# A change to a kernel

A Trainium2 kernel in raw Bass. Each change is traced through the code before it is run; then its result is given, and at the end why.

## The inputs

From the reference program:

~~~python
D_MODEL = 2048
BATCH = 1
SEQ = 256
DEPTH = 1
HEAD_DIM = 128
D_MIX = D_MODEL
GLA_HEADS = D_MIX // 2 // HEAD_DIM
GLA_DK = HEAD_DIM // 2
GLA_DV = HEAD_DIM
GLA_RANK = 16
GLA_TAU = 16.0
GLA_CHUNK = 64
FOX_HEADS = D_MIX // 4 // HEAD_DIM
FOX_BLOCK = 128
MEM_HEADS = 4
MEM_TOKENS = 256
N_OUT_HEADS = GLA_HEADS + FOX_HEADS + MEM_HEADS
D_FF = 4 * D_MODEL
EPS = 1e-6
N_MEM = 256
NSA_HEADS = 16
NSA_GROUPS = 4
NSA_HPG = NSA_HEADS // NSA_GROUPS
HEAD_DIM_2 = 64
NSA_WIDTH = NSA_HEADS * HEAD_DIM_2
KV_WIDTH = NSA_GROUPS * HEAD_DIM_2
CMP_LEN = 32
CMP_STRIDE = 16
CMP_HID = 2 * HEAD_DIM_2
SEL_BLK = 64
SEL_TOPN = 16
WIN = 512
Q_BLK = 128
FORCE_SCORE = 1e4
POOL_WINDOWS = (2, 4, 8, 16)
POOL_GROUPS = 4
POOL_WIDTH = D_MODEL // 2
POOL_GW = POOL_WIDTH // POOL_GROUPS
REL_BUCKETS = 32
REL_MAX_DIST = 2048
X_HEADS = 4
X_HEAD_DIM = 128
X_WIDTH = X_HEADS * X_HEAD_DIM
D_FF_2 = -(-8 * D_MODEL // (3 * 256)) * 256
_drawn_inputs = setup_inputs
def setup_inputs(seed=0):
    out = dict(first_inputs(seed))
    for name, value in second_inputs(seed + 1).items():
        if name != "x":
            out[name + "_2"] = value
    return out
def setup_inputs(seed=0):
    import zlib
    import numpy as np
    out = dict(_drawn_inputs(seed))
    spreads = {}
    factors = {'fox_q_norm_g': 8.0,
     'fox_k_norm_g': 8.0,
     'mem_norm_g': 6.809,
     'mem_q_norm_g': 8.0,
     'mem_k_norm_g': 8.0,
     'out_norm_g': 4.692,
     'mlp_norm_g': 2.924,
     'ln_ffn_post_2': 12.813,
     'cmp_pe_2': 16.68,
     'rel_bias_2': 7.553,
     'ln_mix_pre_2': 8.0,
     'ln_mix_post_2': 8.0,
     'ln_x_pre_2': 8.0,
     'ln_x_post_2': 8.0,
     'ln_mem_2': 8.0,
     'ln_ffn_pre_2': 3.119,
     'pool_scale_2': 8.0}
    for name, (base, spread) in spreads.items():
        noise = np.random.default_rng([zlib.crc32(name.encode()), seed]).standard_normal(out[name].shape)
        drawn = base * np.exp(spread * noise) if base else spread * noise
        out[name] = __import__('jax').numpy.asarray(drawn.astype(out[name].dtype))
    for name, factor in factors.items():
        out[name] = (out[name] * factor).astype(out[name].dtype)
    return out
~~~

## The kernel

This version passes the check below. Parts that the changes do not touch are left out, as marked.

~~~python
from contextlib import ExitStack
import numpy as np
import concourse.bass as bass
from concourse import mybir
F32 = mybir.dt.float32
F32R = mybir.dt.float32r
U32 = mybir.dt.uint32
BF16 = mybir.dt.bfloat16
ACT = mybir.ActivationFunctionType
ALU = mybir.AluOpType
AX = mybir.AxisListType.X
P = 128
S = 256
SB = S // P
D = 2048
KB = D // P
NT = 512
# ... lines 18 to 79 left out
C_MASK = C_PART + 8
# ... lines 81 to 83 left out
def hybrid_blocks_kernel(nc, a, c_base, c_bands, out):
    es = ExitStack()
    with es:
# ... lines 87 to 96 left out
        def sem(name):
            return es.enter_context(nc.semaphore(name))
        raw = sb("raw", [P, SLOTS, CK, NT])
        whi = sb("whi", [P, 4, 2, NT], F32R)
        wlo = sb("wlo", [P, 4, 2, NT], F32R)
# ... lines 102 to 117 left out
        ybuf = sb("ybuf", [P, SB, D], at=proj_at)
# ... lines 119 to 123 left out
        post_gain = sb("post_gain", [P, D], at=proj_at + 16384)
        gained = sb("gained", [P, SB, D], at=spots["mix"])
        whi_last = sb("whi_last", [P, 4, 2, NT], F32R, at=spots["xhi"])
        wlo_last = sb("wlo_last", [P, 4, 2, NT], F32R, at=spots["xlo"])
# ... lines 128 to 131 left out
        uhi2 = sb("uhi2", [P, 4, S], F32R, at=proj_at + 32768)
        ulo2 = sb("ulo2", [P, 4, S], F32R, at=proj_at + 36864)
# ... lines 134 to 154 left out
        pt = sb("pt", [P, 8, 2, P], at=wa + 16384)
# ... lines 156 to 205 left out
        junk2 = sb("junk2", [P, SB * NT], at=base_at + 4 * C_MASK)
# ... lines 207 to 209 left out
        ident = base[:, C_ID:C_ID + P]
        blkmask = base[:, C_BLK:C_BLK + 8]
        ps_a = es.enter_context(nc.psum_tensor("ps_a", [P, 4 * NT], F32))
        ps_b = es.enter_context(nc.psum_tensor("ps_b", [P, 4 * NT], F32))
# ... lines 214 to 219 stand in the diff
            return bank(n)[:, 0:cols].rearrange("p (n s) -> p s n", s=2)
        def streams(v):
            return v.rearrange("p (s n) -> p s n", s=2)
        gates = proj2[:, :, NGL:NU]
        w_loaded = [sem(f"w_loaded{i}") for i in range(SLOTS)]
        cw1_loaded = [sem(f"cw1_loaded{i}") for i in range(2)]
        band_loaded, wpool_loaded = sem("band_loaded"), sem("wpool_loaded")
        hi_done, lo_done, pe_half, evicted = sem("hi_done"), sem("lo_done"), sem("pe_half"), sem("evicted")
        ld = {n: sem(f"ld_{n}") for n in ("ident", "gains", "base", "gw2", "bias", "cmp", "gain", "first", "second")}
        gain_sb, table_in = sem("gain_sb"), sem("table_in")
        feature_squared, feature_summed = sem("feature_squared"), sem("feature_summed")
        first_flat = sem("first_flat")
        flat_hi, flat_lo = sem("flat_hi"), sem("flat_lo")
        flat_loaded = [[sem(f"{n}_flat{j}") for j in range(4)] for n in ("mem", "x")] + [[sem("mem2_flat")] * 4]
        tail_sb, tail_ps = sem("tail_turning"), sem("tail_turned")
        n_sq, n_var, n_std, n_rstd = sem("norm_sq"), sem("norm_var"), sem("norm_std"), sem("norm_rstd")
        t_ps, t_y, t_hi, t_lo = sem("t_ps"), sem("t_y"), sem("t_hi"), sem("t_lo")
        dve_order, act_order = sem("dve_order"), sem("act_order")
        post_sq, post_var, post_std, post_done = sem("post_sq"), sem("post_var"), sem("post_std"), sem("post_done")
        a_tps, a_tsb = sem("att_tps"), sem("att_tsb")
        a_log, a_max, a_exp, a_pps, a_psb, a_o = (
            sem(n) for n in ("att_logits", "att_max", "att_exp", "att_pps", "att_psb", "att_o"))
        gla = {n: sem("gla_" + n) for n in ("turned", "gates", "logs", "d", "e", "q", "k", "zero",
# ... lines 243 to 245 left out
        hn = {n: sem("headnorm_" + n) for n in ("sq", "var", "std", "rstd", "rows")}
        hd = {n: sem("heads_" + n) for n in ("rows", "rowed", "logits", "max", "exp", "turned", "pt", "out", "copied", "sq", "rstd",
                                             "over", "mixed")}
        o_ps, o_hi, o_lo = sem("o_turned"), sem("o_hi"), sem("o_lo")
        u_row_done, u_tps, u_hi, u_lo, d_add = sem("u_row"), sem("u_tps"), sem("u_hi"), sem("u_lo"), sem("down_added")
        row_tile, row_taken = sem("row_tile"), sem("row_taken")
        ns = {n: sem("nsa_" + n) for n in ("dup", "tk", "xpe", "zero", "t2", "t2s", "hid", "gelu", "hidt", "hidr", "kv", "kvs", "t1", "t1s",
                                           "log", "sub", "exp", "gate", "p", "pps", "psb", "oc", "cmp", "yps", "ysb", "pool",
# ... lines 254 to 260 stand in the diff
        at_c, at_q, at_t = 0, 0, 0
        q_after = []
        for name, tiles, chunks in (("memkv", 2, 4), ("in1", 2, 4), ("in1b", T1 - 1, 4), ("wout", 4, 4),
                                    ("mlp", 16, 8), ("in2", T2 - 1, 4), ("tail2", 1, 1), ("in2b", 1, 4), ("br", 8, 2),
                                    ("mixo", 4, 4), ("xk", 1, 4), ("xq", 1, 4), ("xv", 1, 4), ("xo", 4, 1), ("ffn", 11, 12)):
# ... lines 266 to 287 left out
        def _(sp):
            def load(c, src, dst=None, i=None, chunks=0):
                more = 0 if i is None else i
                if c >= SLOTS:
                    sp.wait_ge(lo_done, q_after[c - SLOTS] + more * (2 * chunks))
                d = raw[:, c % SLOTS] if dst is None else dst
                sp.dma_start(d, src).then_inc(w_loaded[c % SLOTS], 16)
# ... lines 295 to 313 left out
            def turned_memory(j):
                sp.dma_start(mem_t[:, 4 * j:4 * j + 4], a["mem_t"][:, 4 * j:4 * j + 4]).then_inc(flat_loaded[0][j], 16)
            sp.dma_start(mem_t[:, 0:2], a["mem_t"][:, 0:2]).then_inc(first_flat, 16)
            sp.dma_start(raw[:, 0, 0:2], rows(w1["memkv"], 0, 2 * P, 0)).then_inc(ld["first"], 16)
            sp.dma_start(mem_t[:, 2:4], a["mem_t"][:, 2:4]).then_inc(flat_loaded[0][0], 16)
            load(0, rows(w1["memkv"], 2 * P, 2 * P, 0), raw[:, 0, 2:4])
            turned_memory(1)
            sp.dma_start(raw[:, 1, 0:2], rows(w1["memkv"], 4 * P, 2 * P, 0)).then_inc(ld["second"], 16)
# ... lines 322 to 353 left out
            sp.wait_ge(pe_half, seg["in2"][1] + 4)
            for kv in range(2):
                sp.dma_start(cw1[kv][:], a["cmp_w1_2"][0, kv].rearrange("(l p) n -> p l n", p=P)).then_inc(cw1_loaded[kv], 16)
            linear("in2", 2, 6)
            sp.wait_ge(ns["hid"], 1)
            sp.dma_start(band[:].rearrange("p b w s -> p (b w s)"), c_bands).then_inc(band_loaded, 16)
# ... lines 360 to 378 left out
            def ffn_in(c, g, i=None):
                for n, w in enumerate((a["w_gate_2"][0], a["w_up_2"][0])):
                    for k in range(4):
                        cols = slice(g * NT, (g + 1) * NT) if i is None else bass.ds(i * NT + g * NT, NT)
# ... lines 383 to 387 left out
            ffn_in(c0 + 8, 1)
            with sp.Fori(0, ng - 2) as i:
                mlp_down(c0 + 16, 0, wd, i, 12)
                ffn_in(c0 + 20, 2, i)
# ... lines 392 to 401 stand in the diff
        s_psq, s_pvar, s_pstd, s_prstd = (small[:, 88 + 2 * n:90 + 2 * n] for n in range(4))
        s_diag = small[:, 16:32]
        s_max, s_sum, s_co, s_neg = small[:, 64:72], small[:, 72:80], small[:, 80:88], small[:, 240:248]
        s_hss, s_hstd, s_hrstd = small[:, 96:128], small[:, 128:160], small[:, 160:192]
# ... lines 406 to 409 left out
        O_PARTS = (slice(8, 12), slice(0, 8), slice(12, 16))
# ... lines 411 to 415 left out
        def branch_part(t, r, b):
            c = r * S if b else 2 * S + r * P
            return slice(c, c + (S if b else P))
# ... lines 419 to 432 left out
        norm_loaded = [None] + [sem(f"{n}_loaded") for n in ("x", "mem2")]
        QUADS = {}
        at = 0
        for name, kb in (("n3", 16), ("n4", 16), ("y1", 16), ("n5", 16), ("n6", 16)):
# ... lines 437 to 459 left out
        def _(act):
            order = [0]
            def link(ins):
                order[0] += 1
                ins.then_inc(act_order, 1)
                act.wait_ge(act_order, order[0])
# ... lines 466 to 471 left out
            def hi(q, i=None, halves=0, chunk=None, kn_=None, cols=NT):
# ... lines 473 to 483 left out
                if kn_ is None:
                    return copy(whi[:, q % 4, :, 0:cols], raw[:, c % SLOTS, 2 * j:2 * j + 2, 0:cols]).then_inc(hi_done, 1)
# ... lines 486 to 495 left out
            def post_squares(t, q_end):
                act.wait_ge(pe_half, q_end)
                if post_tile[0]:
                    act.wait_ge(post_sq, SB * post_tile[0])
                for b in range(SB):
                    nc.scalar.activation(junk2[:, b * NT:(b + 1) * NT], bank(2 * (t % 2) + b), ACT.Square,
                                               accum_out=s_pp[:, 4 * b + post_tile[0] % 4:4 * b + post_tile[0] % 4 + 1]
                                               ).then_inc(post_sq, 1)
# ... lines 504 to 539 left out
            def square_sums(n):
# ... lines 541 to 548 left out
                to = junk_mix if n < 4 else junk3
# ... lines 550 to 597 left out
            def load_post_gain(name):
                act.dma_start(post_gain[:], a[name][0:1, :].to_broadcast([P, D])).then_inc(ld["gain"], 16)
# ... lines 600 to 640 left out
            def exps(ps, half_):
                act.wait_ge(a_max, half_ + 1)
                for y in range(4 * half_, 4 * half_ + 4):
                    ins = nc.scalar.activation(pr[:, y], ps[:, y * S:(y + 1) * S], ACT.Exp, bias=s_neg[:, y:y + 1],
                                               accum_out=s_sum[:, y:y + 1])
                ins.then_inc(a_exp, 1)
            def probs(ps):
# ... lines 648 to 681 left out
            def head_squares(j, b):
# ... lines 683 to 685 left out
                for hh in range(4):
                    y = HEADS[j] + 4 * b + hh
                    ins = nc.scalar.activation(junk_q[:, 4 * b + hh], head_columns(j, b, hh), ACT.Square, scale=s_rstd[:, b:b + 1],
                                               accum_out=s_hss[:, y:y + 1])
# ... lines 690 to 849 left out
            def up_hi(g, i=None, base_=0, to=None, ps=None):
                more = 0 if i is None else i
                act.wait_ge(u_tps, base_ + g + 1 + more)
                to = (uhi if base_ else muhi) if to is None else to
                ps = ps_b[:, 1024:2048] if ps is None else ps
# ... lines 855 to 870 left out
            k0 = 16 + 16 * (ng - 2)
# ... lines 872 to 894 left out
            def sparse(n):
# ... lines 896 to 904 left out
                if n == 32:
                    act.wait_ge(ns["zero"], 1)
                    act.wait_ge(ns["hid"], 1)
                    for kv in range(2):
                        r = slice(kv * HD2, kv * HD2 + NSA_G * N_CMP)
                        nc.scalar.activation(hidt[r], bank(6)[r, 0:P], ACT.Gelu_apprx_tanh).then_inc(ns["gelu"], 1)
# ... lines 911 to 939 left out
                if x is not None:
                    act.wait_ge(nb["pt"], 2 * x + 1)
# ... lines 942 to 944 left out
            def branch_split(g):
# ... lines 946 to 952 left out
                copy(xhi[:, 2 * g:2 * g + 2], src).then_inc(nb["hi"], 1)
# ... lines 954 to 1028 left out
            def gate_hi(k):
# ... lines 1030 to 1032 left out
                copy(whi[:, q % 4], raw[:, c % SLOTS, 2 * (k % 2):2 * (k % 2) + 2]).then_inc(hi_done, 1)
            def values_hi(k):
                act.wait_ge(a_o, 1 + k)
                copy(xhi[:, 2 * k:2 * k + 2], bank(4 + k).rearrange("p (k n) -> p k n", n=S)).then_inc(xa["hi"], 1)
            def row_squares_of(b, t):
                if b:
                    act.wait_ge(pe_half, qx_ + 2 * t + 2)
                else:
                    act.wait_ge(row_tile, t + 1)
                if 4 * b + t:
                    act.wait_ge(post_sq, 8 + 4 * b + t)
                nc.scalar.activation(junk2[:, b * NT:(b + 1) * NT], bank(4 * b + t), ACT.Square,
                                     accum_out=s_pp[:, 4 * b + t:4 * b + t + 1]).then_inc(post_sq, 1)
# ... lines 1046 to 1093 left out
            def gate_rows(g, i=None):
# ... lines 1095 to 1101 left out
                for b in range(SB):
                    nc.scalar.activation(streams(g_row[:, b]), columns(b), ACT.Silu, scale=s_rstd[:, b:b + 1]).then_inc(silu_done, 1)
# ... lines 1104 to 1112 left out
            with act.Fori(0, ng - 2) as i:
                for k in range(24):
                    hi(q0 + 32 + k, i=i, halves=24, chunk=c0 + 16 + k // 2)
# ... lines 1116 to 1118 left out
            k0 = 32 + 24 * (ng - 2)
            def last_hi(k):
                q, c = q0 + k0 + 8 + k, c0 + (k0 + 8 + k) // 2
                act.wait_ge(w_loaded[c % SLOTS], 16 * (loads_before(c) + 1))
                act.wait_ge(pe_half, q0 + k0 if k < 4 else q - 7)
                to = whi_last[:, k] if k < 4 else whi[:, q % 4]
                copy(to, raw[:, c % SLOTS, 2 * (k % 2):2 * (k % 2) + 2]).then_inc(hi_done, 1)
            for k in range(8):
                hi(q0 + k0 + k, chunk=c0 + (k0 + k) // 2)
            last_hi(0)
            up_hi(ng - 1, base_=gbase, to=uhi2, ps=ps_a[:, 0:1024])
            for k in range(1, 8):
# ... lines 1131 to 1143 stand in the diff
        def _(pool):
            def load_rows(n, rows_, src):
                for j in range(4):
                    c = slice(j * NT, (j + 1) * NT)
                    pool.dma_start(rows_[:, :, c], a[src][0].rearrange("(b p) d -> p b d", p=P)[:, :, c]).then_inc(norm_loaded[n], 16)
            def load_flat(n, src):
                for j in range(4):
                    c = slice(4 * j, 4 * j + 4)
# ... lines 1152 to 1220 left out
        def _(dve):
            order = [0]
            V = nc.vector
            def link(ins):
                order[0] += 1
                ins.then_inc(dve_order, 1)
                dve.wait_ge(dve_order, order[0])
            def lo(q, i=None, halves=0, chunk=None, kn_=None, cols=NT):
# ... lines 1229 to 1231 left out
                if kn_ is None:
                    return V.tensor_tensor(wlo[:, q % 4, :, 0:cols], raw[:, c % SLOTS, 2 * j:2 * j + 2, 0:cols],
                                           whi[:, q % 4, :, 0:cols].bitcast(F32), ALU.subtract).then_inc(lo_done, 1)
                n = kn_ * KB // 2
                return V.tensor_tensor(wlo[:, q % 4].rearrange("p k n -> p (k n)")[:, 0:n],
                                       raw[:, c % SLOTS].rearrange("p k n -> p (k n)")[:, j * n:(j + 1) * n],
                                       whi[:, q % 4].rearrange("p k n -> p (k n)")[:, 0:n].bitcast(F32),
                                       ALU.subtract).then_inc(lo_done, 1)
# ... lines 1240 to 1292 left out
            def tail(nth, name, n, before, proj, c1, ahead=None):
# ... lines 1294 to 1302 left out
                V.tensor_copy(stage_t[0:n, 0, 0:S], bank(2 * (t0 % 2))[0:n, 0:S]).then_inc(tail_sb, 1)
# ... lines 1304 to 1307 left out
            def row_scale(n):
                dve.wait_ge(n_sq, n + 1)
                V.tensor_scalar(s_var, s_sq, 1.0 / D, EPS, ALU.mult, ALU.add).then_inc(n_var, 1)
# ... lines 1311 to 1317 left out
            def turned_rows(quads, j, gain):
                t0 = QUADS[quads][0]
                for k in range(2 * j, 2 * j + 2):
# ... lines 1321 to 1324 left out
                    ps = bank(4 + (t0 + k + 2) % 4)
# ... lines 1326 to 1373 left out
            def post_gained(n):
                def evict(t, tile):
                    dve.wait_ge(ld["gain"], 16 * (n + 1))
                    for b in range(SB):
                        dve.wait_ge(post_sq, SB * (4 * n + t) + b + 1)
# ... lines 1379 to 1425 left out
            for j in range(4):
                some("memkv", 12 + j, 13 + j)
                flat_pair(1, j)
                if j == 0:
                    dve.wait_ge(n_sq, 1)
                    V.tensor_scalar(s_var, bank(4)[:, 0:SB], 1.0 / D, EPS, ALU.mult, ALU.add).then_inc(n_var, 1)
# ... lines 1432 to 1437 left out
            def products(x, y, width, out_, blocks=range(SB)):
                for b in blocks:
                    for hh in range(512 // width):
                        c = slice(hh * width, (hh + 1) * width)
                        ins = V.tensor_tensor_reduce(squares[:, b, c], x[:, b, c], y[:, b, c], 1.0, 0.0, ALU.mult, ALU.add,
                                                     accum_out=out_[:, b * (512 // width) + hh:b * (512 // width) + hh + 1])
# ... lines 1444 to 1446 left out
            def head_norm(c):
                V.tensor_scalar(s_hss[:, c], s_hss[:, c], 1.0 / HD, EPS, ALU.mult, ALU.add).then_inc(hn["var"], 1)
# ... lines 1449 to 1481 left out
            def head_maxima(m, to):
# ... lines 1483 to 1487 left out
                if m <= 2:
                    for y in range(first, first + 4):
                        b = y % 2
                        keys = S if b else P
                        ins = V.tensor_tensor_reduce(to[:, y, 0:keys], head_ps(y)[:, 0:keys],
                                                     base[:, C_CAUSAL + b * S:C_CAUSAL + b * S + keys], 1.0, 3 * NEG, ALU.add, ALU.max,
                                                     accum_out=s_max[:, y:y + 1])
# ... lines 1495 to 1505 left out
            def head_var(c):
# ... lines 1507 to 1509 left out
                V.tensor_scalar(ss, ss, 1.0 / HD, EPS, ALU.mult, ALU.add).then_inc(hn["var"], 1)
# ... lines 1511 to 1521 left out
            def gla_sparse(n):
# ... lines 1523 to 1530 left out
                if n == 4:
                    dve.wait_ge(n_sq, 2)
                    V.tensor_scalar(s_var, s_sq, 1.0 / D, EPS, ALU.mult, ALU.add).then_inc(n_var, 1)
# ... lines 1534 to 1543 left out
                if n == 21:
                    dve.wait_ge(gla["turned"], GAPS_TURNED)
                    V.tensor_copy(gat[:], bank(4)[0:GLA_RANK, 0:S]).then_inc(gla["gates"], 1)
                    V.tensor_scalar(fct[:, 0], bank(5)[0:FOX_ROWS, 0:S], fbias[:, 0:1], None, ALU.add).then_inc(gla["gates"], 1)
# ... lines 1548 to 1582 left out
                if n == 37:
# ... lines 1584 to 1592 left out
                    V.scalar_tensor_tensor(fc_parts[:, 0], fct[:, 2], third, fct[:, 0], ALU.mult, ALU.add).then_inc(gla["gates"], 1)
# ... lines 1594 to 1646 left out
            for n in range(-2, 98):
                name, k, cols = in1_slot(n)
                lo(seg[name][1] + k, chunk=seg[name][0] + k // 2, cols=cols)
# ... lines 1650 to 1661 left out
            def maxima(ps):
                dve.wait_ge(a_log, 1)
                for half_ in range(2):
                    c = slice(4 * half_, 4 * half_ + 4)
# ... lines 1666 to 1673 stand in the diff
                    for b in range(SB):
                        d = streams(dst[:, b, t * NT:(t + 1) * NT])
                        ins = V.tensor_tensor(d, d, columns(2 * (tile % 2) + b), ALU.add)
                    ins.then_inc(sem_, 1)
# ... lines 1678 to 1702 left out
            def up_lo(g, i=None, base_=0, pair=None, ps=None):
# ... lines 1704 to 1706 left out
                ps = ps_b[:, 1024:2048] if ps is None else ps
# ... lines 1708 to 1710 left out
            def down_add(dst, t, q, i=None, per=16, first=False, n0=0, banks=2):
# ... lines 1712 to 1714 left out
                for b in range(SB):
                    ps = columns((banks[t % 2] if isinstance(banks, tuple) else banks + 2 * (t % 2)) + b)
# ... lines 1717 to 1739 left out
            k0 = 16 + 16 * (ng - 2)
# ... lines 1741 to 1778 left out
            def branch_maxima(x):
                for t in range(2):
                    dve.wait_ge(nb["logits"], 2 * x + t + 1)
                    for r in range(2):
                        for b in range(SB):
                            y = branch_row(x, t, r, b)
                            ins = V.tensor_tensor_reduce(branch_prob(t, r, b), branch_logits(t, r, b),
                                                         bias[:, 2 * x + t, (0 if b else P):S], 1.0, 3 * NEG, ALU.add, ALU.max,
                                                         accum_out=s_bmax[:, y:y + 1])
# ... lines 1788 to 1790 left out
            def weights(x):
# ... lines 1792 to 1799 left out
                for t in range(2):
# ... lines 1801 to 1805 left out
                    ins.then_inc(nb["scaled"], 1)
# ... lines 1807 to 1817 left out
            def sparse(n):
# ... lines 1819 to 1871 left out
                if n == 58:
                    dve.wait_ge(ns["pps"], 1)
                    V.tensor_copy(pct[:].rearrange("p b x n -> p (b x n)"), bank(5)).then_inc(ns["psb"], 1)
# ... lines 1875 to 1885 left out
                if x is not None:
# ... lines 1887 to 1889 left out
                    V.tensor_tensor(att_o[:, x], head_out_ps(), att_o[:, x], ALU.add).then_inc(nb["y"], 1)
                x = pair_at(n, 8)
                if x is not None:
                    dve.wait_ge(nb["pt"], 2 * x + 2)
# ... lines 1894 to 1900 left out
            def branch_split(g):
                dve.wait_ge(nb["hi"], g + 1)
                src = att_o[:, 2 * g:2 * g + 2] if g < 4 else yt[g // 2 - 2][:, 2 * (g % 2):2 * (g % 2) + 2]
                V.tensor_tensor(xlo[:, 2 * g:2 * g + 2], src, xhi[:, 2 * g:2 * g + 2].bitcast(F32), ALU.subtract).then_inc(nb["lo"], 1)
# ... lines 1905 to 1915 left out
            for k in range(8):
# ... lines 1917 to 1921 left out
                if k == 2:
                    dve.wait_ge(pe_half, qt_ + 2)
                    V.tensor_copy(stage_t[0:TAIL2, 0, 0:S], bank(2 * (tt % 2))[0:TAIL2, 0:S]).then_inc(tail_sb, 1)
# ... lines 1925 to 2008 left out
            for half_ in range(2):
                c = slice(4 * half_, 4 * half_ + 4)
                dve.wait_ge(a_exp, half_ + 1)
                link(V.reciprocal(s_co[:, c], s_sum[:, c]))
                for y in range(4 * half_, 4 * half_ + 4):
# ... lines 2014 to 2023 stand in the diff
                dve.wait_ge(hi_done, q + 1)
                x, low = xo_weights(q, k)
                V.tensor_tensor(low, raw[:, c % SLOTS, 2 * (k % 2):2 * (k % 2) + 2], x.bitcast(F32), ALU.subtract).then_inc(lo_done, 1)
            def values_lo(k):
                dve.wait_ge(xa["hi"], k + 1)
                V.tensor_tensor(xlo[:, 2 * k:2 * k + 2], bank(4 + k).rearrange("p (k n) -> p k n", n=S),
                                xhi[:, 2 * k:2 * k + 2].bitcast(F32), ALU.subtract).then_inc(xa["lo"], 1)
            def row_gained(b, t):
                dve.wait_ge(ld["gain"], 16 * 2)
                dve.wait_ge(post_sq, 8 + 4 * b + t + 1)
                ins = V.tensor_tensor(streams(ybuf[:, b, t * NT:(t + 1) * NT]), columns(4 * b + t),
                                      streams(post_gain[:, t * NT:(t + 1) * NT]), ALU.mult)
# ... lines 2036 to 2039 left out
            def row_norm(b):
                dve.wait_ge(post_sq, 8 + 4 * b + 4)
                link(V.reduce_sum(s_psq[:, b:b + 1], s_pp[:, 4 * b:4 * b + 4], axis=AX))
                V.tensor_scalar(s_pvar[:, b:b + 1], s_psq[:, b:b + 1], 1.0 / D, EPS, ALU.mult, ALU.add).then_inc(post_var, 1)
# ... lines 2044 to 2114 left out
            for k in range(24):
# ... lines 2116 to 2118 left out
                if k in (4, 6, 8, 10):
                    down_add(ybuf, k // 2 - 2, q0 + 32 + k - 2, first=True, banks=4)
                if k == 18:
                    up_lo(1, base_=gbase)
            with dve.Fori(1, ng - 2) as i:
                for k in range(24):
                    lo(q0 + 32 + k, i, 24, chunk=c0 + 16 + k // 2)
                    if k == 2:
                        up_rows(1, i)
                    if k in (4, 6, 8, 10):
                        t = k // 2 - 2
                        down_add(ybuf, t, q0 + 32 + k - 2, i, 24, n0=dbase + t - 3, banks=4)
                    if k == 18:
                        up_lo(1, i, gbase)
            k0 = 32 + 24 * (ng - 2)
            def last_lo(k):
                q, c = q0 + k0 + 8 + k, c0 + (k0 + 8 + k) // 2
                dve.wait_ge(hi_done, q + 1)
                to, x = (wlo_last[:, k], whi_last[:, k]) if k < 4 else (wlo[:, q % 4], whi[:, q % 4])
                V.tensor_tensor(to, raw[:, c % SLOTS, 2 * (k % 2):2 * (k % 2) + 2], x.bitcast(F32), ALU.subtract).then_inc(lo_done, 1)
            def last_sum(b, t):
# ... lines 2140 to 2157 stand in the diff
                if k < 8:
                    lo(q0 + k0 + k, chunk=c0 + (k0 + k) // 2)
                else:
                    last_lo(k - 8)
                if k == 2:
                    up_rows(ng - 1)
                if k in (4, 6, 8):
                    t = k // 2 - 2
                    down_add(ybuf, t, q0 + k0 + k - 2, n0=dbase + 4 * (ng - 2) + t - 3, banks=4)
                if k == 10:
                    down_add(ybuf, 3, q0 + k0 + 8, n0=dbase + 4 * (ng - 2), banks=4)
                if k == 8:
                    up_lo(ng - 1, base_=gbase, pair=(uhi2, ulo2), ps=ps_a[:, 0:1024])
# ... lines 2171 to 2174 left out
            last_gain(0, 0)
            last_sum(0, 2)
            last_gain(0, 1)
            last_gain(0, 2)
# ... lines 2179 to 2188 stand in the diff
            mm = nc.tensor.matmul
            def half(q, banks, kbs, first, last, i=None, halves=0, xh=None, xl=None, cols=NT):
                xh, xl = (xhi, xlo) if xh is None else (xh, xl)
                more = 0 if i is None else i
                pe.wait_ge(lo_done, q + 1 + more * halves)
                w0, w1_ = whi[:, q % 4], wlo[:, q % 4]
                for j, kb in enumerate(kbs):
                    for b in range(SB):
                        o = bank(banks[b])[:, 0:cols]
                        low = xl[kb // 8] if isinstance(xl, tuple) else xl
                        x0, x1 = xh[:, kb, b * P:(b + 1) * P], low[:, kb, b * P:(b + 1) * P]
                        m0, m1 = walked(w0[:, j, 0:cols]), walked(w1_[:, j, 0:cols])
                        mm(o, x0, m0, start=first and j == 0, stop=False)
                        mm(o, x0, m1, start=False, stop=False)
                        ins = mm(o, x1, m0, start=False, stop=last and j == len(kbs) - 1)
# ... lines 2204 to 2224 left out
            def tail(name, n, halves=range(2)):
# ... lines 2226 to 2229 left out
                for k in halves:
                    q = q0 + k
                    pe.wait_ge(lo_done, q + 1)
                    w0, w1_ = (w[:, q % 4].rearrange("p k n -> p (k n)")[:, 0:8 * n].rearrange("p (k n) -> p k n", n=n) for w in (whi, wlo))
                    for j in range(8):
                        x0, x1 = xhi[:, 8 * k + j], xlo[:, 8 * k + j]
# ... lines 2236 to 2332 left out
            def head_weigh(m, src, v):
                pe.wait_ge(hd["pt"], 2 * m)
# ... lines 2335 to 2345 left out
            def gla_sparse(n):
# ... lines 2347 to 2394 left out
                if n == 59:
                    pe.wait_ge(hd["pt"], 1)
# ... lines 2397 to 2417 left out
                if n == 76:
                    pe.wait_ge(hd["pt"], 3)
# ... lines 2420 to 2476 left out
            def u_transposes(g, i=None, base_=0, ps=None):
# ... lines 2478 to 2482 left out
                ps = ps_b[:, 1024:2048] if ps is None else ps
# ... lines 2484 to 2512 left out
            k0 = 16 + 16 * (ng - 2)
# ... lines 2514 to 2534 left out
            def branch_qk(x):
                for t in range(2):
# ... lines 2537 to 2540 left out
                    mm(ps_b[:, c + 2 * S:c + 3 * S], nqt[r, x, 0:P], k[:, :, 0:P], start=True, stop=True).then_inc(nb["logits"], 1)
            def branch_turn(x):
                for t in range(2):
                    pe.wait_ge(nb["scaled"], 2 * x + t + 1)
# ... lines 2545 to 2549 left out
                    ins.then_inc(nb["pt"], 1)
# ... lines 2551 to 2567 left out
            def sparse(n):
# ... lines 2569 to 2594 left out
                if n == 32:
                    pe.wait_ge(ns["gelu"], 2)
                    nc.tensor.transpose(bank(7)[:, 0:P], hidt[:], ident).then_inc(ns["hidt"], 1)
# ... lines 2598 to 2674 left out
            def split_done(j):
                pe.wait_ge(nb["lo"], j + 1)
# ... lines 2677 to 2692 left out
            def transposes_of(ps, qs, ks):
                for n, src in enumerate((qs, ks)):
                    for x in range(4):
                        for b in range(SB):
                            ins = nc.tensor.transpose(ps[:, n * 1024 + x * S + b * P:n * 1024 + x * S + (b + 1) * P],
                                                      src[:, b, x * P:(x + 1) * P], ident)
                ins.then_inc(a_tps, 1)
            def logits(ps):
                pe.wait_ge(a_tsb, 1)
                for hh in range(4):
                    for b in range(SB):
# ... lines 2704 to 2713 stand in the diff
            def residual_rows(j):
                pe.wait_ge(post_done, 2 * (j + 1))
            pe.wait_ge(flat_lo, 24)
            tile("xk", 0, x=(x2hi, x2lo), behind={4 + j: (lambda j=j: turn_group("n5", h, residual_rows, j)) for j in range(4)})
# ... lines 2718 to 2720 left out
                if k % 2 == 0:
                    pe.wait_ge(t_lo, QUADS["n5"][0] + k + 2)
                half(q0 + k, (2 * (t0 % 2), 2 * (t0 % 2) + 1), (2 * k, 2 * k + 1), k == 0, k == 7)
            def rows_turned():
# ... lines 2725 to 2736 stand in the diff
                if hh % 2:
                    ins.then_inc(a_o, 1)
            def half_rows(q, weights, b, o, kbs, first, last):
                pe.wait_ge(lo_done, q + 1)
                w0, w1_ = weights
                for j, kb in enumerate(kbs):
                    x0, x1 = xhi[:, kb, b * P:(b + 1) * P], xlo[:, kb, b * P:(b + 1) * P]
                    m0, m1 = walked(w0[:, j]), walked(w1_[:, j])
                    mm(o, x0, m0, start=first and j == 0, stop=False)
                    mm(o, x0, m1, start=False, stop=False)
                    ins = mm(o, x1, m0, start=False, stop=last and j == 1)
# ... lines 2748 to 2750 left out
            def row_turn(b, j):
                pe.wait_ge(post_done, 8 + 4 * b + j + 1)
                for kb, _, ps in row_quad(b, j):
                    ins = nc.tensor.transpose(ps, h[:, b, kb * P:(kb + 1) * P], ident)
# ... lines 2755 to 2758 left out
            for n in range(8):
                if n < 2:
                    pe.wait_ge(xa["lo"], n + 1)
                ins = half_rows(q0 + n, xo_weights(q0 + n, n), 0, bank(n // 2), (2 * (n % 2), 2 * (n % 2) + 1), n % 2 == 0, n % 2 == 1)
                if n % 2:
                    ins.then_inc(row_tile, 1)
# ... lines 2765 to 2826 left out
            k0 = 32 + 24 * (ng - 2)
            pe.wait_ge(u_lo, gbase + ng - 1)
            for t in range(4):
                if t == 2:
                    u_transposes(ng - 1, base_=gbase, ps=ps_a[:, 0:1024])
                down_tile(q0 + k0 + 2 * t, t, dbase + 4 * (ng - 2) + t - 1, banks=4)
            pe.wait_ge(u_lo, gbase + ng)
            pe.wait_ge(silu_done, sbase + 2 * ng)
            for b in range(SB):
                if b:
# ... lines 2837 to 2854 stand in the diff
_GAINS = ["attn_norm_g", "mem_norm_g", "mlp_norm_g", "ln_mix_pre_2", "ln_x_pre_2", "ln_mem_2", "ln_ffn_pre_2", "out_norm_g",
          "gla_a_b", "fox_q_norm_g", "fox_k_norm_g", "mem_q_norm_g", "mem_k_norm_g", "pool_scale_2"]
def laid_out(inputs, index):
    flat = {n + "_t": np.asarray(inputs[n])[0].reshape(S, KB, P).transpose(2, 1, 0) for n in ("x", "mem", "mem_2")}
    flat["gains_t"] = np.concatenate([np.asarray(inputs[n]).reshape(-1, P) for n in _GAINS]).T
# ... lines 2860 to 2873 left out
def kernel(**inputs):
# ... lines 2875 to 2879 left out
    values = {name: np.ascontiguousarray(inputs[name]) for name in _INS}
# ... lines 2881 to 2892 left out
~~~

## The check

Each version is built for the chip and then run in the instruction-level simulator with its race detector on. The run must end, and the outputs must be finite and agree with the reference within bounds. A version can fail by a data race, a semaphore race, a deadlock, NaN or inf, wrong values, a read of memory that it has not written, or a refusal by the build. The simulator fills memory that was never written with NaN and refuses most reads of bytes that still belong to an earlier tile.

## Change 1, to the kernel above

~~~diff
--- before.py
+++ after.py
@@ -214,6 +214,9 @@
         def bank(n):
             t = ps_a if n < 4 else ps_b
             return t[:, (n % 4) * NT:(n % 4 + 1) * NT]
+        def row_pieces(b):
+            starts = (0, 512, 1024, 1536, 1792, 2048) if b else (0, 512, 1024, 1536, 2048)
+            return [slice(*c) for c in zip(starts, starts[1:])]
         def walked(v):
             return v.rearrange("p (s n) -> p n s", s=2)
         def columns(n, cols=NT):
@@ -254,7 +257,7 @@
                                            "pooled")}
         nb = {n: sem("branch_" + n) for n in ("logits", "max", "exp", "scaled", "pt", "pt_act", "pt_dve", "pv", "y", "hi", "lo")}
         merge_gate, y1_done = sem("merge_gate"), sem("y1_done")
-        xa = {n: sem("xattn_" + n) for n in ("scaled", "values", "hi", "lo")}
+        xa = {n: sem("xattn_" + n) for n in ("scaled", "values", "probs", "hi", "lo")}
         silu_done = sem("silu_done")
         stored = sem("stored")
         seg = {}
@@ -392,10 +395,10 @@
             mlp_down(c0 + 12 * ng - 8, ng - 2, wd)
             mlp_down(c0 + 12 * ng - 4, ng - 1, wd)
             for b in range(SB):
-                for t in range(4):
+                for t, c in enumerate(row_pieces(b)):
                     sp.wait_ge(post_done, 16 + 4 * b + t + 1)
-                    sp.dma_start(out[0, b * P:(b + 1) * P, t * NT:(t + 1) * NT], h[:, b, t * NT:(t + 1) * NT]).then_inc(stored, 16)
-            sp.wait_ge(stored, 16 * SB * 4)
+                    sp.dma_start(out[0, b * P:(b + 1) * P, c], h[:, b, c]).then_inc(stored, 16)
+            sp.wait_ge(stored, 16 * (SB * 4 + 1))
         s_rstd2 = small[:, 250:252]
         s_sq, s_var, s_std, s_rstd = (small[:, 2 * n:2 * n + 2] for n in range(4))
         s_pp = small[:, 8:16]
@@ -1131,13 +1134,15 @@
                 last_hi(k)
             load_sqrt()
             for b in range(SB):
-                for t in range(4):
+                for t, c in enumerate(row_pieces(b)):
                     n = 4 * b + t
                     act.wait_ge(row_taken, n + 1)
                     if n > 1:
                         act.wait_ge(post_sq, 16 + n - 1)
-                    nc.scalar.activation(junk2[:, (n % 2) * NT:(n % 2 + 1) * NT], ybuf[:, b, t * NT:(t + 1) * NT], ACT.Square,
-                                         accum_out=s_pp[:, n:n + 1]).then_inc(post_sq, 1)
+                    to = (n % 2) * NT
+                    y = n if b == 0 else (4, 5, 6, 3, 7)[t]
+                    nc.scalar.activation(junk2[:, to:to + c.stop - c.start], ybuf[:, b, c], ACT.Square,
+                                         accum_out=s_pp[:, y:y + 1]).then_inc(post_sq, 1)
                 act.wait_ge(post_var, 4 + b)
                 nc.scalar.activation(s_pstd[:, b:b + 1], s_pvar[:, b:b + 1], ACT.Sqrt).then_inc(post_std, 1)
         @block.gpsimd
@@ -1666,8 +1671,8 @@
                     link(V.reduce_max(s_max[:, c], ps[:, half_ * 1024:(half_ + 1) * 1024].rearrange("p (y k) -> p y k", k=S), axis=AX))
                     V.tensor_scalar(s_neg[:, c], s_max[:, c], -1.0, None, ALU.mult).then_inc(a_max, 1)
             def turned_probs(ps):
-                dve.wait_ge(a_pps, 1)
-                V.tensor_copy(pt[:, 4:8], ps[:, 1024:2048].rearrange("p (x k n) -> p x k n", k=2, n=P)).then_inc(a_psb, 1)
+                dve.wait_ge(a_pps, 2)
+                V.tensor_copy(pt[:, 4:8], ps[:, 1024:2048].rearrange("p (x k n) -> p x k n", k=2, n=P)).then_inc(xa["probs"], 1)
             def add_to(dst, sem_):
                 def evict(t, tile):
                     dve.wait_ge(norm_loaded[1], 128)
@@ -2014,10 +2019,10 @@
                     ins = V.tensor_scalar(pr[:, y], pr[:, y], s_co[:, y:y + 1], None, ALU.mult)
                 ins.then_inc(xa["scaled"], 1)
             ahead_of("xo")
-            turned_probs(ps_b)
             dve.wait_ge(pe_half, q_end("xv"))
             V.tensor_scalar(streams(xkv[:, 1, 512:1024]), columns(2 * (seg["xv"][2] % 2) + 1), s_rstd2[:, 1:2], None, ALU.mult
                             ).then_inc(xa["values"], 1)
+            turned_probs(ps_b)
             cx, qx_, tx = seg["xo"]
             def xo_lo(k):
                 q, c = qx_ + k, cx + k // 2
@@ -2140,18 +2145,26 @@
                 dve.wait_ge(row_tile, 4 + 4 * b + t + 1)
                 d = streams(ybuf[:, b, t * NT:(t + 1) * NT])
                 V.tensor_tensor(d, d, columns((2, 3, 0, 1)[t] if b == 0 else 4 + t), ALU.add).then_inc(row_taken, 1)
+            def last_piece(n):
+                dve.wait_ge(row_tile, 12 + n)
+                c = slice(256 * n, 256 * n + 256)
+                d = streams(ybuf[:, 1, 3 * NT:4 * NT][:, c])
+                V.tensor_tensor(d, d, columns((7, 2)[n], 256), ALU.add).then_inc(row_taken, 1)
+            def piece_gain(n):
+                dve.wait_ge(row_taken, 8 + n)
+                c = slice(3 * NT + 256 * n, 3 * NT + 256 * n + 256)
+                return V.tensor_tensor(gained[:, 1, c], ybuf[:, 1, c], post_gain[:, c], ALU.mult)
             def last_gain(b, t):
                 dve.wait_ge(row_taken, 4 * b + t + 1)
                 c = slice(t * NT, (t + 1) * NT)
                 return V.tensor_tensor(gained[:, b, c], ybuf[:, b, c], post_gain[:, c], ALU.mult)
             def last_rows(b):
-                dve.wait_ge(post_sq, 16 + 4 * b + 4)
-                link(V.reduce_sum(s_psq[:, b:b + 1], s_pp[:, 4 * b:4 * b + 4], axis=AX))
+                dve.wait_ge(post_sq, 16 + 5 * b + 4)
+                link(V.reduce_sum(s_psq[:, b:b + 1], s_pp[:, 3 * b:5 * b + 4 - b], axis=AX))
                 V.tensor_scalar(s_pvar[:, b:b + 1], s_psq[:, b:b + 1], 1.0 / D, EPS, ALU.mult, ALU.add).then_inc(post_var, 1)
                 dve.wait_ge(post_std, 4 + b)
                 link(V.reciprocal(s_prstd[:, b:b + 1], s_pstd[:, b:b + 1]))
-                for t in range(4):
-                    c = slice(t * NT, (t + 1) * NT)
+                for c in row_pieces(b):
                     V.scalar_tensor_tensor(h[:, b, c], gained[:, b, c], s_prstd[:, b:b + 1], h[:, b, c], ALU.mult,
                                            ALU.add).then_inc(post_done, 1)
             for k in range(16):
@@ -2179,10 +2192,13 @@
             last_sum(0, 3)
             link(last_gain(0, 3))
             last_rows(0)
-            for t in range(4):
+            for t in range(3):
                 last_sum(1, t)
-                ins = last_gain(1, t)
-            link(ins)
+                last_gain(1, t)
+            last_piece(0)
+            piece_gain(0)
+            last_piece(1)
+            link(piece_gain(1))
             last_rows(1)
         @block.tensor
         def _(pe):
@@ -2704,10 +2720,9 @@
                         y = 2 * hh + b
                         ins = mm(ps[:, y * S:(y + 1) * S], qt[:, hh, b * P:(b + 1) * P], kt[:, hh, 0:S], start=True, stop=True)
                 return ins
-            def turn(ps):
-                for y in range(8):
-                    if y % 4 == 0:
-                        pe.wait_ge(xa["scaled"], y // 4 + 1)
+            def turn(ps, half_):
+                pe.wait_ge(xa["scaled"], half_ + 1)
+                for y in range(4 * half_, 4 * half_ + 4):
                     for k in range(2):
                         ins = nc.tensor.transpose(ps[:, y * S + k * P:y * S + (k + 1) * P], pr[:, y, k * P:(k + 1) * P], ident)
                 ins.then_inc(a_pps, 1)
@@ -2725,12 +2740,15 @@
                 pe.wait_ge(evicted, seg["xv"][2])
                 transposes_of(ps_b, qx, xkv)
             def rows_weighed():
-                turn(ps_b)
+                turn(ps_b, 0)
             tile("xv", 0, x=(x2hi, x2lo), behind={1: rows_turned, 2: lambda: logits(ps_b).then_inc(a_log, 1), 6: rows_weighed})
-            pe.wait_ge(a_psb, 2)
+            turn(ps_b, 1)
+            pe.wait_ge(a_psb, 1)
             pe.wait_ge(evicted, seg["xo"][2])
             pe.wait_ge(xa["values"], 1)
             for hh in range(4):
+                if hh == 2:
+                    pe.wait_ge(xa["probs"], 1)
                 for k in range(SB):
                     ins = mm(ps_b[:, hh * S:(hh + 1) * S], xkv[:, k, 512 + hh * HD:512 + (hh + 1) * HD], pt[:, 2 * hh:2 * hh + 2, k],
                              start=k == 0, stop=k == 1)
@@ -2837,18 +2855,23 @@
                     pe.wait_ge(d_add, dbase + 4 * (ng - 1))
                 for t in range(4):
                     o = bank((2, 3, 0, 1)[t] if b == 0 else 4 + t)
-                    for k in range(2 * t, 2 * t + 2):
-                        q = q0 + k0 + 8 + k
-                        pe.wait_ge(lo_done, q + 1)
-                        w0, w1_ = (whi_last[:, k], wlo_last[:, k]) if k < 4 else (whi[:, q % 4], wlo[:, q % 4])
-                        for j in range(2):
-                            kb = 2 * (k % 2) + j
-                            x0, x1 = uhi2[:, kb, b * P:(b + 1) * P], ulo2[:, kb, b * P:(b + 1) * P]
-                            m0, m1 = walked(w0[:, j]), walked(w1_[:, j])
-                            mm(o, x0, m0, start=kb == 0, stop=False)
-                            mm(o, x0, m1, start=False, stop=False)
-                            ins = mm(o, x1, m0, start=False, stop=kb == 3)
-                    ins.then_inc(row_tile, 1)
+                    for c in ((0, 256), (256, 512)) if (b, t) == (1, 3) else ((0, 512),):
+                        if c[0]:
+                            pe.wait_ge(row_taken, 1)
+                            o = bank(2)
+                        o = o[:, 0:c[1] - c[0]]
+                        for k in range(2 * t, 2 * t + 2):
+                            q = q0 + k0 + 8 + k
+                            pe.wait_ge(lo_done, q + 1)
+                            w0, w1_ = (whi_last[:, k], wlo_last[:, k]) if k < 4 else (whi[:, q % 4], wlo[:, q % 4])
+                            for j in range(2):
+                                kb = 2 * (k % 2) + j
+                                x0, x1 = uhi2[:, kb, b * P:(b + 1) * P], ulo2[:, kb, b * P:(b + 1) * P]
+                                m0, m1 = walked(w0[:, j, c[0]:c[1]]), walked(w1_[:, j, c[0]:c[1]])
+                                mm(o, x0, m0, start=kb == 0, stop=False)
+                                mm(o, x0, m1, start=False, stop=False)
+                                ins = mm(o, x1, m0, start=False, stop=kb == 3)
+                        ins.then_inc(row_tile, 1)
 _INS = ["x", "mem", "w_in", "gla_a_w2", "fox_f_b", "w_mem_kv", "w_out", "w_up", "w_down", "mem_2", "ln_mix_post_2", "ln_x_post_2",
         "ln_ffn_post_2", "w_in_2", "cmp_w1_2", "w_pool_2", "w_br_attn_2", "w_br_pool_2", "w_mix_out_2",
         "w_xq_2", "w_xkv_2", "w_xo_2", "w_gate_2", "w_up_2", "w_down_2"]
~~~

### Trace

1. The hunks, in diff order.
- `row_pieces(b)` is new: four 512-wide slices for b=0; 512, 512, 512, 256, 256 for b=1.
- Semaphore `xa["probs"]` is added.
- The SP stores go piece by piece, with a final `stored` target of 144.
- The last ACT squares use the pieces, `junk2`, and `s_pp` columns (4,5,6,3,7) for b=1.
- `turned_probs` waits for `a_pps` 2 and increments `xa["probs"]`. It now follows the `xa["values"]` write.
- `last_piece`, `piece_gain` and `last_rows` are added or altered, as are the DVE calls that use them.
- `turn(ps, half_)` is split; its second half follows the `xv` tile. The product waits for `a_psb` 1, then `xa["probs"]` 1 at hh=2.
- The last PE tile (b=1, t=3) is computed as two 256-column pieces in banks 7 and 2.

2. Stores and `post_done`. The base count is 16. For b=0 the waits are 17 to 20, and `last_rows(0)` issues four increments. For b=1 the waits are 21 to 25, and `last_rows(1)` issues five. The slices agree because both sides use `row_pieces`. Nine stores give 9 × 16 = 144 = `16 * (SB * 4 + 1)`. These counts close.

3. ACT squares. n runs 0 to 3, then 4 to 8, with waits on `row_taken` 1 to 9. DVE increments `row_taken` four times for b=0, three for t=0..2 of b=1, and twice in `last_piece`: 9. `post_sq` goes 16 to 25. `last_rows` waits 16+0+4 = 20, then 16+5+4 = 25. Both are exact.

4. `junk2` reuse. At n=8 the offset is 0, last written at n=6. The wait `16 + n - 1` = 23 means squares n=0..6 have completed, so the old writer has finished. At n=7 the offset is 512, and the wait 22 covers n=5. The 256-wide output fits in 1024 columns.

5. Is `s_pp` column 3 overwritten while still needed? It holds the b=0, t=3 sum, and n=7 rewrites it. ACT waits `post_var` 4 before any b=1 square. The printed squares imply one eight-square normalisation and two `row_norm` calls before this, so increment 4 is that of `last_rows(0)`. It follows `link(V.reduce_sum(...))`, which waits for the reduction to complete. The reader has therefore finished. The b=1 reduction takes `3 * b:5 * b + 4 - b` = 3:8, columns 3, 4, 5, 6, 7, exactly the five written. For b=0 it is 0:4. There is no ninth column and no double count.

6. DVE last sums. `row_tile` is 4 after the first `xo` row, 8 after b=0, 11 after three tiles of b=1, then 12 and 13. `last_sum(1, 0..2)` waits 9, 10, 11; `last_piece` waits 12 and 13. `piece_gain(0)` waits `row_taken` 8 and `piece_gain(1)` waits 9; these are the increments of the matching `last_piece`. The same-engine read after write thus has a semaphore, which the Trainium skill on VectorE requires. The final `link(piece_gain(1))` orders every earlier gain on the FIFO DVE before `last_rows(1)`.

7. Column order. PE feeds `walked(w0[:, j, 0:256])`, so output column 2n+s holds source column 128s+n. `columns(bank, 256)` reads back as [s, n] with n up to 128, and `streams` of a 256-wide slice has the same [2,128] form. Piece 1 takes weights 256:512 and adds to `ybuf` columns 1792:2048. Had the piece been interleaved at width 512 the values would be permuted; it is not. Each piece starts at kb=0 and stops at kb=3, with k=6 and 7, so all four contraction blocks and three products are present.

8. Can the piece in bank 2 collide with a DVE read? Bank 2 held b=0, t=0. `last_sum(0, 0)` reads it, and it is the first `row_taken` increment; the printed order continues with `last_gain(0, 0)` and then `last_sum(0, 2)`, and ACT's n=0 wait for 1 confirms the base of zero. PE waits `row_taken` 1 before rewriting. DVE may meanwhile read banks 3, 0, 1, 4, 5, 6 or 7, all different banks. The Trainium skill on PSUM makes a collision a matter of bank and quadrant, and `first_mm` clears only its own bank. Bank 7 is complete before its `row_tile` 12, and PE then leaves it. Since `last_sum(0,0)` does not depend on either piece, the new wait makes no cycle.

9. Is the weight ring still valid for piece 1? k=6,7 are the final weight halves in `whi`/`wlo`, and `last_hi` goes no further. Both pieces can read them with no later overwrite.

10. The split turn. `turn(ps_b, 0)` waits `xa["scaled"]` 1 and writes y=0..3, columns 0:1024, banks 4 and 5. `turn(ps_b, 1)` waits 2 and writes banks 6 and 7. `a_pps` becomes 1, then 2, both from PE. DVE copies 1024:2048 after 2. ACT's half is in omitted `probs`; the old total of two `a_psb` increments and the DVE's `pt[:, 4:8]` leave it `pt[:, 0:4]` from the lower half, which `a_pps` 1 now covers. ACT on banks 4/5 and PE on 6/7 are disjoint. Exponentials of half 1 finish before `xa["scaled"]` 2, so banks 6/7 are free.

11. The product. hh=0,1 read `pt` 0:4 and write bank 4 after `a_psb` 1. hh=2,3 read `pt` 4:8 after `xa["probs"]` 1 and write bank 5, which ACT's copy has left. DVE reading 6/7 beside the writes to bank 4 touches no shared bank. With `turned_probs` off `a_psb`, one increment remains and the wait is 1.

12. A cycle around the moved DVE lines? DVE issues both `xa["scaled"]` increments, then waits `pe_half` for the end of `xv`. PE reaches that needing only `xa["scaled"]` 1 and `xv` weights. PE then issues `turn(ps_b, 1)` with 2 already available, and DVE's `a_pps` 2 follows. ACT needs only `a_pps` 1. The order is acyclic.

13. Does ACT leaving its `a_pps` wait earlier overwrite `pr` under the second turn? `values_hi` waits `a_o`, which PE raises after that turn. The placement of `pr` and the targets of `xo_weights` are in omitted lines, so any alias there cannot be decided.

14. The riskiest new access is PE's reuse of bank 2, closed by `pe.wait_ge(row_taken, 1)`; next is `s_pp` column 3, closed by `act.wait_ge(post_var, 4 + b)`. No printed line yields a fault, so the forecast is a pass, with a small reserve for the omitted aliases.

Verdict before the run: it passes the check (chance of passing: 88 in 100).

### Result

The version passed the check. It also gave the right result on a Trainium2 chip.

## Why change 1 passed

A near version failed with a data race:

~~~text
PsumBankConflict: PSUM bank conflict (core 0): DVE READ(ps_b) and the earlier PE WRITE(ps_b) both use PSUM bank 7, partitions 0-31, and nothing orders them: the earlier instruction is PE instruction #11743 and engine DVE is only synchronized with PE instructions through #11731.
Prior Instruction I-14169 :  PE Matmult out=[dt.float32@ps_b_set+1792:[[2048, 128], [1, 256]]] in=[dt.float32r@whi_50_set+1792:[[4096, 128], [1, 128], [128, 2]], dt.float32r@ulo2_80_set+896:[[1024, 128], [1, 128]]] start_tensor_calc=False stop_tensor_calc=True tile_size=(128, 128) tile_position=(0, 0)  update:S[row_tile]++1
[cut]
~~~

From that version to this one:

~~~diff
--- before.py
+++ after.py
@@ -2150,5 +2150,5 @@
                 c = slice(256 * n, 256 * n + 256)
                 d = streams(ybuf[:, 1, 3 * NT:4 * NT][:, c])
-                V.tensor_tensor(d, d, bank(7)[:, c].rearrange("p (n s) -> p s n", s=2), ALU.add).then_inc(row_taken, 1)
+                V.tensor_tensor(d, d, columns((7, 2)[n], 256), ALU.add).then_inc(row_taken, 1)
             def piece_gain(n):
                 dve.wait_ge(row_taken, 8 + n)
@@ -2857,4 +2857,8 @@
                     o = bank((2, 3, 0, 1)[t] if b == 0 else 4 + t)
                     for c in ((0, 256), (256, 512)) if (b, t) == (1, 3) else ((0, 512),):
+                        if c[0]:
+                            pe.wait_ge(row_taken, 1)
+                            o = bank(2)
+                        o = o[:, 0:c[1] - c[0]]
                         for k in range(2 * t, 2 * t + 2):
                             q = q0 + k0 + 8 + k
@@ -2865,7 +2869,7 @@
                                 x0, x1 = uhi2[:, kb, b * P:(b + 1) * P], ulo2[:, kb, b * P:(b + 1) * P]
                                 m0, m1 = walked(w0[:, j, c[0]:c[1]]), walked(w1_[:, j, c[0]:c[1]])
-                                mm(o[:, c[0]:c[1]], x0, m0, start=kb == 0, stop=False)
-                                mm(o[:, c[0]:c[1]], x0, m1, start=False, stop=False)
-                                ins = mm(o[:, c[0]:c[1]], x1, m0, start=False, stop=kb == 3)
+                                mm(o, x0, m0, start=kb == 0, stop=False)
+                                mm(o, x0, m1, start=False, stop=False)
+                                ins = mm(o, x1, m0, start=False, stop=kb == 3)
                         ins.then_inc(row_tile, 1)
 _INS = ["x", "mem", "w_in", "gla_a_w2", "fox_f_b", "w_mem_kv", "w_out", "w_up", "w_down", "mem_2", "ln_mix_post_2", "ln_x_post_2",
~~~

The easiest place to break was the last PE tile, b=1 and t=3, now made in two 256-column pieces so that DVE can add the first while PE computes the second. `last_piece(0)` waits only for `row_tile` 12, which piece 0 raises, so its read runs beside piece 1.

The near version wrote piece 1 through `o[:, c[0]:c[1]]`, still in bank 7, and read it with `bank(7)[:, c]`. The message shows exactly that write: `ps_b_set+1792` is 3 × 512 + 256, with 256 columns. Each piece has 2 × 2 × 3 = 12 matmuls, and #11743 − #11731 = 12, so DVE was synchronised through the last matmul of piece 0 and not with the last of piece 1. The columns were disjoint, but the message and the Trainium skill on PSUM both judge by bank, not address.

Here `o = bank(2)` moves piece 1, and `columns((7, 2)[n], 256)` reads it there. Bank 2 had held b=0, t=0; `pe.wait_ge(row_taken, 1)` orders PE behind the DVE add that read it. DVE waits `row_tile` 13 before reading the new contents. Removing the `row_taken` wait alone is not run.

The trace in hindsight. The forecast was right. Step 8 decided it, with the counts in step 6: bank 7 is left after `row_tile` 12, and bank 2 is reused behind `row_taken` 1. The counts recompute: 144 for `stored`, 25 for `post_sq`, `s_pp` columns 3 to 7.



Step 8 leans on left-out lines for `last_sum(0, 0)` being the first `row_taken` increment. Step 10 infers ACT's half of the copy from omitted `probs`, step 12 takes ACT's `a_pps` wait from there too, and step 5 infers the `post_var` base. Step 13 left possible aliases of `pr` and `xo_weights` open. The simulator run shows no race there for this version, and the chip run gave right values.

To carry over. When a PSUM tile is split so that one engine reads the first piece while PE computes the second, check that the pieces lie in different banks, and that the reused bank's last reader is waited for. Disjoint columns of one bank are not enough.
